# A change to a kernel

A Trainium2 kernel in Tile. Each change is traced through the code before it is run; then its result is given, and at the end why.

## The inputs

From the reference program:

~~~python
D_MODEL = 2048
BATCH = 1
SEQ = 512
DEPTH = 1
FOX_HEAD_DIM = 128
FOX_WIDTH = D_MODEL // 2
FOX_HEADS = FOX_WIDTH // FOX_HEAD_DIM
RWKV_HEAD_DIM = 64
RWKV_WIDTH = D_MODEL // 2
RWKV_HEADS = RWKV_WIDTH // RWKV_HEAD_DIM
DECAY_LORA = max(32, int(round(D_MODEL ** 0.5 * 1.8 / 32)) * 32)
AAA_LORA = max(32, int(round(D_MODEL ** 0.5 * 1.8 / 32)) * 32)
Q_BLOCK = 128
RMS_EPS = 1e-6
GN_EPS = 64e-5
L2_EPS = 1e-12
FOX_SIZES = (FOX_WIDTH, FOX_WIDTH, FOX_WIDTH, FOX_WIDTH, FOX_HEADS)
RWKV_SIZES = (RWKV_WIDTH, RWKV_WIDTH, RWKV_WIDTH, RWKV_WIDTH, DECAY_LORA, AAA_LORA)
FOX_COLS = sum(FOX_SIZES)
RWKV_COLS = sum(RWKV_SIZES)
IN_COLS = FOX_COLS + RWKV_COLS + 2 * D_MODEL
kernel_name = "fox_rwkv7_gated_parallel_hybrid"
_drawn_inputs = setup_inputs
def setup_inputs(seed: int = 0) -> dict:
    key = jax.random.key(seed)
    ks = jax.random.split(key, 20)
    n = jax.random.normal
    L, D = DEPTH, D_MODEL
    return {
        "x": n(ks[0], (BATCH, SEQ, D), jnp.float32),
        "norm_gain": 1.0 + 0.05 * n(ks[1], (L, D), jnp.float32),
        "w_in": n(ks[2], (L, D, IN_COLS), jnp.float32) * D ** -0.5,
        "fox_forget_bias": 3.0 + 0.5 * n(ks[3], (L, FOX_HEADS), jnp.float32),
        "rwkv_shift_mix": jax.random.uniform(ks[4], (L, RWKV_COLS), jnp.float32),
        "rwkv_w0": jax.random.uniform(ks[5], (L, RWKV_WIDTH), jnp.float32, -6.5, -1.5),
        "rwkv_w2": n(ks[6], (L, DECAY_LORA, RWKV_WIDTH), jnp.float32) * 0.5 * DECAY_LORA ** -0.5,
        "rwkv_a0": 0.1 * n(ks[7], (L, RWKV_WIDTH), jnp.float32),
        "rwkv_a2": n(ks[8], (L, AAA_LORA, RWKV_WIDTH), jnp.float32) * AAA_LORA ** -0.5,
        "rwkv_k_k": 0.85 + 0.05 * n(ks[9], (L, RWKV_WIDTH), jnp.float32),
        "rwkv_k_a": 1.0 + 0.05 * n(ks[10], (L, RWKV_WIDTH), jnp.float32),
        "rwkv_r_k": -0.04 + 0.02 * n(ks[11], (L, RWKV_HEADS, RWKV_HEAD_DIM), jnp.float32),
        "rwkv_ln_w": 1.0 + 0.05 * n(ks[12], (L, RWKV_WIDTH), jnp.float32),
        "rwkv_ln_b": 0.02 * n(ks[13], (L, RWKV_WIDTH), jnp.float32),
        "w_proj_fox": n(ks[14], (L, FOX_WIDTH, D), jnp.float32) * FOX_WIDTH ** -0.5,
        "w_proj_rwkv": n(ks[15], (L, RWKV_WIDTH, D), jnp.float32) * RWKV_WIDTH ** -0.5,
        "w_out": n(ks[16], (L, D, D), jnp.float32) * D ** -0.5,
        "final_norm_gain": 1.0 + 0.05 * n(ks[17], (D,), jnp.float32),
    }
def setup_inputs(seed=0):
    import zlib
    import numpy as np
    out = dict(_drawn_inputs(seed))
    spreads = {}
    factors = {'rwkv_w2': 8.0,
     'rwkv_a0': 6.271,
     'rwkv_k_k': 4.531,
     'rwkv_k_a': 4.337,
     'rwkv_r_k': 4.888,
     'rwkv_ln_w': 4.73,
     'rwkv_ln_b': 8.0}
    for name, (base, spread) in spreads.items():
        noise = np.random.default_rng([zlib.crc32(name.encode()), seed]).standard_normal(out[name].shape)
        drawn = base * np.exp(spread * noise) if base else spread * noise
        out[name] = __import__('jax').numpy.asarray(drawn.astype(out[name].dtype))
    for name, factor in factors.items():
        out[name] = (out[name] * factor).astype(out[name].dtype)
    return out
~~~

## The kernel

This version passes the check below. Parts that the changes do not touch are left out, as marked.

~~~python
import math
from contextlib import ExitStack
import concourse.bass as bass
import concourse.tile as tile
from concourse import mybir
from concourse.masks import make_identity
from concourse._compat import with_exitstack
F32 = mybir.dt.float32
F32R = mybir.dt.float32r
AF = mybir.ActivationFunctionType
ALU = mybir.AluOpType
AX = mybir.AxisListType
PSUM = bass.MemoryType.PSUM
DRAM = bass.MemoryType.DRAM
P = 128
D = 2048
T = 512
KC = D // P
NP = 8
NH = 8
CH = 64
NC = T // CH
LORA = 96
FW = 1024
RW0 = 4 * FW + NH
GA0 = RW0 + 4 * FW + 2 * LORA
GB0 = GA0 + D
RMS_EPS = 1e-6
GN_EPS = 64e-5
L2_EPS = 1e-12
DECAY = math.exp(-0.5)
BIG = 3.0e38
R_MU, R_MUW, R_MUA, R_W0, R_A0, R_KK, R_KA, R_RK, R_LNW, R_LNB = 0, 32, 33, 34, 42, 50, 58, 66, 74, 82
RS = 4
HP = 300
HF = 100
HV = 300
BB = 2
AHEAD = 8
SQ2 = 6
SQ3 = 14
RAWS = 5
LAG = {"in": 3.57, "vt0": 11.25, "vt": 1.47, "sc0": 9.77, "sc": 8.02, "bt": 1.78, "inv": 5.04, "sub": 42.0, "gp": 2.84, "ch": 1.31, "z": 1.2, "sa": 1.6, "st": 2.01, "gn": 3.3, "gv": 1.42, "f0": 4.37, "f1": 2.11, "f2": 11.56, "f3": 3.14, "f4": 4.67, "f5": 16.0, "f6": 1.12}
@with_exitstack
def hybrid_layer(
    ctx: ExitStack,
    tc: tile.TileContext,
    x, norm_gain, w_in, fox_forget_bias, rwkv_shift_mix, rwkv_w0, rwkv_w2, rwkv_a0, rwkv_a2,
    rwkv_k_k, rwkv_k_a, rwkv_r_k, rwkv_ln_w, rwkv_ln_b, w_proj_fox, w_proj_rwkv, w_out,
    final_norm_gain, out,
):
    nc = tc.nc
    V, S, G, PE = nc.vector, nc.scalar, nc.gpsimd, nc.tensor
    x = x[0]
    out = out[0]
    w_in = w_in[0]
    const = ctx.enter_context(tc.tile_pool(name="const", bufs=1))
    dram = ctx.enter_context(tc.tile_pool(name="dram", bufs=1, space=DRAM))
    hpool = ctx.enter_context(tc.tile_pool(name="hpool", bufs=1, reuse_waits="tile"))
    wpool = ctx.enter_context(tc.tile_pool(name="wpool", bufs=1))
    psm = ctx.enter_context(tc.tile_pool(name="psm", bufs=1, space=PSUM))
    clock = [0.0]
    class Worker:
        def __init__(self, gen, after):
            self.gen, self.after, self.ready, self.done = gen, after, clock[0], False
        def runnable(self):
            return not self.done and all(w is None or w.done for w in self.after)
        def step(self):
            try:
                self.ready = clock[0] + next(self.gen)
            except StopIteration:
                self.done = True
    workers = []
    def spawn(gen, after=(), first=True):
        w = Worker(gen, after)
        workers.insert(0, w) if first else workers.append(w)
        return w
    def step_one(force=False):
        live = [w for w in workers if w.runnable()]
        ready = [w for w in live if w.ready <= clock[0]]
        if not ready and force and live:
            ready = [min(live, key=lambda w: w.ready)]
            clock[0] = max(clock[0], ready[0].ready)
        if ready:
            ready[0].step()
            workers[:] = [w for w in workers if not w.done]
        return bool(ready)
    def drive(main):
        for item in main:
            if item == "wait":
                step_one(force=True)
            while step_one():
                pass
        while workers:
            step_one(force=True)
    def until(cond):
        while not cond():
            yield "wait"
    def mm(out, lhsT, rhs, start=True, stop=True, **kw):
        n = 1
        for d in rhs.shape[1:]:
            n *= d
        if rhs.dtype == F32R:
            clock[0] += max(n, 256) / 2370
        else:
            clock[0] += max(4 * n, {128: 514, 64: 230, 32: 150}.get(lhsT.shape[-1], 514)) / 2370
        PE.matmul(out, lhsT=lhsT, rhs=rhs, start=start, stop=stop, **kw)
    def tr(out, in_):
        clock[0] += 0.107
        PE.transpose(out, in_, ident)
    def ps_mm(name):
        return psm.tile([P, T], F32, tag="mm", bufs=2, name=name)
    def ps_ms(name):
        return psm.tile([P, T], F32, tag="ms", bufs=3, name=name)
    def ps_y(name):
        return psm.tile([P, T], F32, tag="y", bufs=1, name=name)
    def ps_ch(name):
        return psm.tile([P, 2, CH], F32, tag="ch", bufs=2, name=name)
    ctx.enter_context(tc.manual_schedule(engines={mybir.EngineType.PE, mybir.EngineType.SP}))
    ident = const.tile([P, P], F32, name="ident")
    make_identity(nc, ident)
    xload = ExitStack()
    xpool = xload.enter_context(tc.tile_pool(name="xpool", bufs=1))
    start = ExitStack()
    start.enter_context(tc.manual_schedule(engines={mybir.EngineType.Activation, mybir.EngineType.DVE}))
    eps_rms = const.tile([P, 1], F32, name="eps_rms")
    V.memset(eps_rms, RMS_EPS)
    junk = xpool.tile([P, D], F32, name="junk")
    S.activation(junk[:, 0:1], eps_rms, AF.Sqrt)
    grow = xpool.tile([KC, P], F32, name="grow")
    G.dma_start(grow, norm_gain.rearrange("o (r c) -> (o r) c", c=P))
    xts = [xpool.tile([P, D], F32, tag="xt", bufs=4, name=f"x_{tb}") for tb in range(4)]
    def load_x(eng, tb, hf):
        cols = slice(hf * 1024, (hf + 1) * 1024)
        eng.dma_start(xts[tb][:, cols], x[tb * P:(tb + 1) * P, cols])
# ... lines 136 to 138 left out
    prow = xpool.tile([P, P], F32, name="prow")
    V.memset(prow, 0.0)
    flat = lambda a: a.rearrange("o (r c) -> (o r) c", c=P)
    def load_params():
        nc.sync.dma_start(prow[R_MU:R_MU + 32, :], flat(rwkv_shift_mix[:, 0:4 * FW]))
        nc.sync.dma_start(prow[R_MUW:R_MUW + 1, 0:LORA], rwkv_shift_mix[:, 4 * FW:4 * FW + LORA])
        nc.sync.dma_start(prow[R_MUW:R_MUW + 1, LORA:LORA + NH], fox_forget_bias)
        nc.sync.dma_start(prow[R_MUA:R_MUA + 1, 0:LORA], rwkv_shift_mix[:, 4 * FW + LORA:4 * FW + 2 * LORA])
        for r0, src in ((R_W0, rwkv_w0), (R_A0, rwkv_a0), (R_KK, rwkv_k_k), (R_KA, rwkv_k_a),
                        (R_LNW, rwkv_ln_w), (R_LNB, rwkv_ln_b)):
            nc.sync.dma_start(prow[r0:r0 + 8, :], flat(src))
        nc.sync.dma_start(prow[R_RK:R_RK + 8, :], rwkv_r_k.rearrange("o (r e) c -> (o r) (e c)", e=2))
    eps_gn = const.tile([P, 1], F32, name="eps_gn")
    V.memset(eps_gn, GN_EPS)
    hhi = hpool.tile([P, KC, T], F32R, tag="hi", name="hhi")
    hlo = hpool.tile([P, KC, T], F32R, tag="lo", name="hlo")
    sss = [xpool.tile([P, 4], F32, name=f"ss_{tb}") for tb in range(4)]
    def norm_rows(tb, scale=True):
        xt, ss = xts[tb], sss[tb]
        for hf in range(2):
            S.activation(junk[:, 0:1024], xt[:, hf * 1024:(hf + 1) * 1024], AF.Square, accum_out=ss[:, hf:hf + 1])
        V.tensor_tensor(ss[:, 0:1], ss[:, 0:1], ss[:, 1:2], ALU.add)
        S.activation(ss[:, 2:3], ss[:, 0:1], AF.Sqrt, bias=eps_rms, scale=1.0 / D)
        V.reciprocal(ss[:, 3:4], ss[:, 2:3])
        if scale:
            scale_rows(tb)
    def scale_rows(tb):
        xt, ss = xts[tb], sss[tb]
        for q in range(4):
            sl = slice(q * 512, (q + 1) * 512)
            V.tensor_scalar(xt[:, sl], xt[:, sl], ss[:, 3:4], None, ALU.mult)
    def turn(hf, j):
        t = slice(256 * hf, 256 * hf + 256)
        n = j // 2 % 5
        pt = (ps_ms if n < 3 else ps_mm if n < 4 else ps_y)(f"xT_{hf}_{j}")
        for i in range(2):
            for b in range(2):
# ... lines 176 to 182 left out
    HK = 4
# ... lines 184 to 186 left out
    def load_raw(name, srcs, nk, M):
        raw = wpool.tile([P, nk, M], F32, tag="raw", bufs=RAWS, name=f"raw_{name}")
        for off, src in srcs:
            nc.sync.dma_start(raw[:, :, off:off + src.shape[1]], src.rearrange("(k p) m -> p k m", p=P))
        return raw
    def next_piece():
        i = used[0]
        used[0] += 1
        while len(raws) < min(i + (RAWS + 1 if i > 3 else 4), len(pieces)):
            raws.append(load_raw(*pieces[len(raws)]))
        split_pieces(i + (3 if i > 3 else 1))
        got = parts[i]
        parts[i] = None
        return got
    def split_pieces(n):
        while len(parts) < min(n, len(pieces)):
# ... lines 203 to 205 left out
            whi = wpool.tile([P, nk, M], F32R, tag="whi", bufs=4, name=f"whi_{name}")
            wlo = wpool.tile([P, nk, M], F32R, tag="wlo", bufs=4, name=f"wlo_{name}")
# ... lines 208 to 214 left out
    def add_tile(name, srcs, M=P, nk=KC):
        spec[name] = (M, nk)
        for k0 in range(0, nk, HK):
            pieces.append((f"{name}_{k0}", [(o, s[k0 * P:(k0 + HK) * P, :]) for o, s in srcs], HK, M))
    def product(ps, name, hi, lo):
        M, nk = spec[name]
        for k0 in range(0, nk, HK):
            whi, wlo = next_piece()
            for k in range(HK):
                kk = k0 + k
                mm(ps[0:M, :], whi[:, k, :], hi(kk), start=(kk == 0), stop=False)
                yield
                mm(ps[0:M, :], whi[:, k, :], lo(kk), start=False, stop=False)
                yield
                mm(ps[0:M, :], wlo[:, k, :], hi(kk), start=False, stop=(kk == nk - 1))
                yield
    def u_tile(name):
        ps = ps_mm(f"u_{name}")
        yield from product(ps, name, lambda k: hhi[:, k, :], lambda k: hlo[:, k, :])
        return ps
# ... lines 235 to 240 left out
    def add_unit(kind, i):
        if kind == "rw":
            for nm, blk in (("k", 1), ("r", 0), ("z", 3), ("v", 2)):
                c0 = RW0 + blk * FW + i * P
                add_tile(f"{nm}{i}", [(0, w_in[:, c0:c0 + P])])
        else:
            for nm, blk in (("q", 0), ("k", 1), ("v", 2), ("z", 3)):
                c0 = blk * FW + i * P
                add_tile(f"f{nm}{i}", [(0, w_in[:, c0:c0 + P])])
    for u in units:
        add_unit(*u)
    WIN = 3
# ... lines 253 to 270 left out
    gcol = xpool.tile([P, KC], F32, name="gcol")
# ... lines 272 to 277 left out
    MW = LORA + NH
    for hf in range(2):
        t = slice(256 * hf, 256 * hf + 256)
        for j in range(0, KC + AHEAD, 2):
# ... lines 282 to 294 left out
            for kk in range(j - AHEAD, j - AHEAD + 2):
                whi, wlo = wd_w[kk // 4]
                mm(ps_wd[0:MW, t], whi[:, kk % 4, :], hhi[:, kk, t], start=(kk == 0), stop=False)
                mm(ps_wd[0:MW, t], whi[:, kk % 4, :], hlo[:, kk, t], start=False, stop=False)
                mm(ps_wd[0:MW, t], wlo[:, kk % 4, :], hhi[:, kk, t], start=False, stop=(kk == KC - 1))
            if hf == 1 and j - AHEAD in (4, 8, 12):
                split_pieces(4 + (j - AHEAD) // 4)
    start.close()
    par = const.tile([P, P], F32, name="par")
# ... lines 304 to 306 left out
    par1m = const.tile([P, 34], F32, name="par1m")
    V.tensor_scalar(par1m, par[:, 0:34], -1.0, 1.0, ALU.mult, ALU.add)
    parh = const.tile([P, 16], F32, name="parh")
    V.tensor_scalar(parh, par[:, R_W0:R_W0 + 16], 0.5, None, ALU.mult)
    parka = const.tile([P, 16], F32, name="parka")
    V.tensor_scalar(parka[:, 0:8], par[:, R_KA:R_KA + 8], 0.5, None, ALU.mult)
    V.tensor_scalar(parka[:, 8:16], par[:, R_KA:R_KA + 8], -0.5, 1.0, ALU.mult, ALU.add)
    xload.close()
    cmask = const.tile([P, P], F32, name="cmask")
    G.memset(cmask, 0.0)
    G.affine_select(out=cmask, in_=cmask, compare_op=ALU.is_ge, fill=BIG, base=0, pattern=[[-1, P]], channel_multiplier=1)
    smask = const.tile([P, P], F32, name="smask")
# ... lines 319 to 325 left out
    fox = fox_stack.enter_context(tc.tile_pool(name="fox", bufs=1, reuse_waits="tile"))
    keep = fox_stack.enter_context(tc.tile_pool(name="keep", bufs=1, reuse_waits="tile"))
    KEEP = ("t0", "a", "t2", "EK")
    rw_stack = ExitStack()
    rw = rw_stack.enter_context(tc.tile_pool(name="rw", bufs=1, reuse_waits="tile"))
    vT = rw.tile([P, CH + T + CH], F32, name="vT")
    G.memset(vT[:, 0:CH], 0.0)
    G.memset(vT[:, CH + T:], 0.0)
    E1s = [rw.tile([P, NC, CH + 1], F32, name=f"E1_{i}") for i in range(2)]
    for t in E1s:
        G.memset(t[:, :, 0:1], 1.0)
    DTs = [rw.tile([P, NC, P], F32, name=f"DT_{i}") for i in range(2)]
    for t in DTs:
        G.memset(t, 0.0)
    bones = const.tile([P, P], F32R, name="bones")
    ones2 = keep.tile([P, T], F32, tag="t0", name="ones2")[:, 0:P]
# ... lines 342 to 345 left out
    def split(hi, lo, a):
        S.copy(hi, a)
        V.tensor_tensor(lo, a, hi.bitcast(F32), ALU.subtract)
    def head_sums(ps, hi, lo):
        mm(ps, bones, hi, start=True, stop=False)
        mm(ps, bones, lo, start=False, stop=True)
    delta = rw.tile([P, 8, 32], mybir.dt.bfloat16, name="delta")
    G.memset(delta, 0.0)
# ... lines 354 to 356 left out
    reset = rw.tile([P, NC, CH], mybir.dt.bfloat16, name="reset")
    G.memset(reset, 1.0)
    G.memset(reset[:, :, 0:1], 0.0)
    def shift(dst, ps, col, M=P):
        mu, mu1 = par[0:M, col:col + 1], par1m[0:M, col:col + 1]
        S.activation(dst[:, 0:1], ps[0:M, 0:1], AF.Copy, scale=mu1)
        S.activation(dst[:, 1:T], ps[0:M, 0:T - 1], AF.Copy, scale=mu)
        V.scalar_tensor_tensor(dst[:, 1:T], ps[0:M, 1:T], mu1, dst[:, 1:T], ALU.mult, ALU.add)
    wds, ads = ([const.tile([LORA, T], F32R, name=f"{n}{i}") for i in "hl"] for n in ("wd", "ad"))
    def three(ps, a, b, start=True, stop=True):
        mm(ps, a[0], b[0], start=start, stop=False)
        mm(ps, a[0], b[1], start=False, stop=False)
        mm(ps, a[1], b[0], start=False, stop=stop)
    wd = keep.tile([LORA, T], F32, tag="t2", name="wd")
    shift(wd, ps_wd, R_MUW, LORA)
    S.activation(wd, wd, AF.Tanh)
    split(*wds, wd)
    F0, F1 = LORA, LORA + NH
    fx = keep.tile([P, T], F32, tag="t0", name="fx")
    S.activation(fx[F0:F1], ps_wd[F0:F1, :], AF.Identity, bias=par[F0:F1, R_MUW:R_MUW + 1])
    fa = keep.tile([P, T], F32, tag="a", name="fa")
# ... lines 378 to 381 left out
    fo = keep.tile([P, 2, T], F32, tag="EK", name="fo")[:, 0, :]
    G.memset(fo[F0:F1], 1.0)
    fc = rw.tile([P, T], F32, tag="t3", name="fc")
    V.tensor_tensor_scan(fc[F0:F1], fo[F0:F1], fx[F0:F1], 0.0, ALU.mult, ALU.add)
    c_dram = dram.tile([NH, T], F32, name="c_dram")
    G.dma_start(c_dram, fc[F0:F1])
    oa_d = dram.tile([NH, P, T], F32, name="oa_d")
    ob_d = dram.tile([NP, P, T], F32, name="ob_d")
    def tt(eng, o, a, b, op=ALU.mult):
        eng.tensor_tensor(o, a, b, op)
    def c3(a):
        return a.rearrange("p (c t) -> p c t", t=CH)
    hs = [slice(0, 64), slice(64, 128)]
    free = {}
    made, zs = {}, {}
    def rwkv_prep(p, r, k):
        def w(tag, shape=(P, T), n=None, bufs=1, dt=F32):
            return (keep if tag in KEEP else rw).tile(list(shape), dt, tag=tag, name=f"{n or tag}_{p}", bufs=bufs)
        def col(base):
            return par[:, base + p:base + p + 1]
        v = vT[:, CH:CH + T]
        E1, DT = E1s[p % 2], DTs[p % 2]
        lora = w("W", (LORA, 2, P), n="lora")
        nc.sync.dma_start(lora[:, 0, :], rwkv_w2[0][:, p * P:(p + 1) * P])
        nc.sync.dma_start(lora[:, 1, :], rwkv_a2[0][:, p * P:(p + 1) * P])
        lo2 = [w("lora", (LORA, 2, P), dt=F32R, n="lora_h"), w("Wt", (LORA, 2, P), dt=F32R, n="lora_l")]
        split(*lo2, lora)
        ksq = w("t2", n="ksq")
        S.activation(ksq, k, AF.Square, scale=col(R_KK))
        khi, klo = w("t3", n="khi", dt=F32R), w("t0", n="klo", dt=F32R)
        split(khi, klo, ksq)
        yield LAG["in"]
        psk = ps_ms(f"kn_{p}")
        head_sums(psk, khi, klo)
        ps = ps_ms(f"lw_{p}")
        three(ps, [l[:, 0, :] for l in lo2], wds)
        t0 = w("t0", n="tz")
        S.activation(t0, ps, AF.Tanh, bias=parh[:, p:p + 1], scale=0.5)
        V.tensor_scalar(t0, t0, -0.5 * DECAY, -0.5 * DECAY, ALU.mult, ALU.add)
        V.tensor_tensor_scan(t0, reset.rearrange("p c t -> p (c t)"), t0, 0.0, ALU.mult, ALU.add)
        S.activation(E1[:, :, 1:CH + 1], c3(t0), AF.Exp)
        EK = w("EK", (P, 2, T))
        E2, kp = EK[:, 0, :], EK[:, 1, :]
        S.activation(E2, t0, AF.Exp, scale=-1.0)
        ps = ps_ms(f"la_{p}")
        three(ps, [l[:, 1, :] for l in lo2], ads)
        a = w("a")
        S.activation(a, ps, AF.Tanh, bias=parh[:, 8 + p:9 + p], scale=0.5)
        S.activation(kp, a, AF.Identity, bias=parka[:, 8 + p:9 + p], scale=parka[:, p:p + 1])
        G.tensor_scalar(a, a, 0.5, 0.5, ALU.mult, ALU.add)
        tt(V, kp, kp, k)
        t3 = w("t3", n="kn")
        S.activation(t3, psk, AF.Sqrt)
        V.tensor_scalar(t3, t3, L2_EPS, None, ALU.max)
        for q4 in range(RS):
            sl = slice(q4 * T // RS, (q4 + 1) * T // RS)
            V.reciprocal(t3[:, sl], t3[:, sl])
        kk = t3
        V.scalar_tensor_tensor(kk, k, col(R_KK), t3, ALU.mult, ALU.mult)
        AR = w("AR", (P, NC, 2 * CH), bufs=2)
        V.scalar_tensor_tensor(AR[:, :, 0:CH], c3(kk), -1.0, E1[:, :, 0:CH], ALU.mult, ALU.mult)
        tt(V, AR[:, :, CH:], c3(r), E1[:, :, 1:CH + 1])
        BK = w("BK", (P, NC, 2 * CH))
        tt(G, kk, kk, a)
        for q in range(2):
            h = hs[q]
            tt(V, BK[h, :, 64 - 64 * q:128 - 64 * q], c3(kp)[h], c3(E2)[h])
        for q in range(2):
            h = hs[q]
            tt(V, BK[h, :, 64 * q:64 * q + 64], c3(kk)[h], c3(E2)[h])
        t2 = w("t2", n="rkk")
        V.scalar_tensor_tensor(t2, r, col(R_RK), kp, ALU.mult, ALU.mult)
        rhi, rlo = w("t0", n="rhi", dt=F32R), w("t3", n="rlo", dt=F32R)
        split(rhi, rlo, t2)
        free["rk"] = p
        yield LAG["vt0"]
        while free.get("vin", -1) < p:
            yield 1.0
        SV, AV = w("SV", (P, NC, 2, CH), bufs=2), w("AV", (P, NC, 2, CH), bufs=2)
        for w0 in (0, 4, 8):
            ps = ps_ms(f"vt_{p}_{w0}").rearrange("p (c t) -> p c t", c=4)
            n = min(4, 9 - w0)
            for i in range(n):
                tr(ps[:, i, :], vT[:, (w0 + i) * CH:(w0 + i) * CH + P])
            n0 = min(n, 8 - w0)
            if n0 > 0:
                S.copy(SV[64:128, w0:w0 + n0, 0, :], ps[64:128, 0:n0, 0:64])
            s1 = 1 if w0 == 0 else 0
            S.copy(SV[0:64, w0 + s1 - 1:w0 + n - 1, 1, :], ps[0:64, s1:n, 64:128])
            yield LAG["vt"]
        ps = ps_ms(f"bn_{p}")
        head_sums(ps, rhi, rlo)
        bonus = w("bonus", bufs=BB)
        tt(V, bonus, ps, v)
        free["v"] = p
        for q in range(2):
            h = hs[1 - q]
            vm = w(f"vm{q}", (P, NC))
            V.tensor_reduce(vm[h], SV[h, :, q, :], AX.X, ALU.add)
            V.scalar_tensor_tensor(SV[h, :, q, :], vm[h].unsqueeze(2).broadcast_to([64, NC, CH]), -1.0 / 64,
                                   SV[h, :, q, :], ALU.mult, ALU.add)
            G.tensor_copy(AV[h, :, q, :], SV[h, :, q, :])
            G.memset(SV[hs[q], 0, q, :], 0.0)
        yield LAG["sc0"]
        while free.get("chain", -1) < p - 2:
            yield 1.0
        Gm = w("G", (P, NC, 2, 2, CH), bufs=2)
        mask4 = smask.rearrange("p (k t) -> p k t", k=2)[:, None].broadcast_to([P, 4, 2, CH])
        for hf in range(2):
            cs = slice(4 * hf, 4 * hf + 4)
            pss = [ps_ms(f"sc_{p}_{hf}_{q}").rearrange("p (c t) -> p c t", c=4) for q in range(2)]
            for c in range(4):
                for q in range(2):
                    h = hs[q]
                    mm(pss[q][:, c, :], BK[h, 4 * hf + c, :], AR[h, 4 * hf + c, :])
            for q in range(2):
                tt(V, Gm[:, cs, :, q, :], pss[q].rearrange("p c (k t) -> p c k t", k=2), mask4)
            yield LAG["sc"]
        l_d = dram.tile([32, 32, 32], F32, tag="l_d", bufs=2, name=f"l_d_{p}")
        for q in range(2):
            for b in range(2):
                o = 64 * q + 32 * b
                nc.sync.dma_start(l_d[16 * q + 8 * b:16 * q + 8 * b + 8].rearrange("c s t -> s c t"),
                                  Gm[o:o + 32, :, 0, q, 32 * b:32 * b + 32])
        Lt = w("EK", (P, 32, 32), n="Lt")
        for g in range(4):
            nc.sync.dma_start(Lt[32 * g:32 * g + 32], l_d)
        V.memset(Lt.rearrange("p s t -> p (s t)")[:, 0:1024:33], 1.0)
        W = w("W", (P, 8, 32))
        V.tensor_copy(W, delta)
        tmp = w("Wt", (P, 8, 32))
        for i in range(1, 32):
            tt(V, tmp[:, :, 0:i + 1], W[:, :, 0:i + 1],
               Lt[:, 0:i + 1, i].unsqueeze(1).broadcast_to([P, 8, i + 1]))
            V.tensor_reduce(W[:, :, i], tmp[:, :, 0:i + 1], AX.X, ALU.add)
        free["rw"] = p
        yield LAG["sub"]
        w_d = dram.tile([32, 4, 256], F32, tag="w_d", bufs=2, name=f"w_d_{p}")
        for g in range(4):
            nc.sync.dma_start(w_d[:, g, :], W[32 * g:32 * g + 32].rearrange("p a b -> p (a b)"))
        w_d4 = w_d.rearrange("b g (j i) -> (g j) b i", i=32)
        W1 = w("W", (P, NC, 32), n="W1")
        for q in range(2):
            nc.sync.dma_start(W1[64 * q:64 * q + 32], w_d4[:, 16 * q:16 * q + 8, :])
        for q in range(2):
            for b in range(2):
                o = 64 * q + 32 * b
                nc.sync.dma_start(DT[o:o + 32, :, o:o + 32], w_d4[:, 16 * q + 8 * b:16 * q + 8 * b + 8, :])
        A1 = w("Wt", (P, NC, 32), n="A1")
        for q in range(2):
            h = slice(64 * q, 64 * q + 32)
            V.transpose(A1[h].rearrange("p a b -> p (a b)"), W1[h].rearrange("p a b -> p (a b)"))
        yield LAG["inv"]
        while free.get("chain", -1) < p - 1:
            yield 1.0
        BT = w("BT", (P, NC, P))
        for hf in range(2):
            ps = ps_ms(f"bt_{p}_{hf}")
            for c in range(4):
                tr(ps[:, c * P:(c + 1) * P], BK[:, 4 * hf + c, :])
            S.copy(BT[:, 4 * hf:4 * hf + 4, :], ps.rearrange("p (c t) -> p c t", c=4))
            yield LAG["bt"]
        gp = ps_ms(f"gp_{p}").rearrange("p (c t) -> p c t", t=32)
        for c in range(NC):
            for q in range(2):
                h = slice(64 * q, 64 * q + 32)
                h2 = slice(64 * q + 32, 64 * q + 64)
                mm(gp[h2, c, :], Gm[h, c, 0, q, 32:64], A1[h, c, :], tile_position=(64 * q, 64 * q + 32))
        GP = w("W", (P, NC, 32), n="GP")
        for q in range(2):
            h2 = slice(64 * q + 32, 64 * q + 64)
            (V.tensor_copy if q else S.copy)(GP[h2], gp[h2, 0:NC, :])
        yield LAG["gp"]
        dp = ps_ms(f"dp_{p}").rearrange("p (c t) -> p c t", t=32)
        for c in range(NC):
            for q in range(2):
                h = slice(64 * q, 64 * q + 32)
                h2 = slice(64 * q + 32, 64 * q + 64)
                mm(dp[h, c, :], GP[h2, c, :], DT[h2, c, h2], tile_position=(64 * q + 32, 64 * q))
        for q in range(2):
            h = slice(64 * q, 64 * q + 32)
            (V.tensor_copy if q else S.copy)(DT[h, :, 64 * q + 32:64 * q + 64], dp[h, 0:NC, :])
            S.copy(Gm[hs[q], :, 0, q, :], AR[hs[q], :, 0:CH])
        made[p] = (AR, BT, DT, SV, AV, Gm, E1, bonus)
    def rwkv_chain(p):
        def w(tag, shape=(P, T), n=None, bufs=1, dt=F32):
            return (keep if tag in KEEP else rw).tile(list(shape), dt, tag=tag, name=f"{n or tag}_{p}", bufs=bufs)
        def col(base):
            return par[:, base + p:base + p + 1]
        AR, BT, DT, SV, AV, Gm, E1, bonus = made.pop(p)
        yield LAG["ch"]
        for c in range(NC):
            with tc.high_priority(offset=HP):
                zp = ps_ch(f"z_{p}_{c}")
                mm(zp, Gm[:, c, 0].rearrange("p q t -> p (q t)"), SV[:, c])
                zt = w("zt", (P, CH), bufs=2)
                V.tensor_copy(zt[hs[0]], zp[hs[0], 0, :])
                S.copy(zt[hs[1]], zp[hs[1], 1, :])
                pre = w("pre", (P, CH))
                if c < NC - 1:
                    for q in range(2):
                        S.activation(pre[hs[q]], SV[hs[q], c, q, :], AF.Copy, scale=E1[hs[q], c, CH:CH + 1])
            yield LAG["z"]
            with tc.high_priority(offset=HP):
                sa = ps_ch(f"sa_{p}_{c}")
                mm(sa[:, 0, :], DT[:, c, :], zt)
                V.tensor_copy(AV[hs[0], c, 0, :], sa[hs[0], 0, :])
                S.copy(AV[hs[1], c, 1, :], sa[hs[1], 0, :])
            yield LAG["sa"]
            if c < NC - 1:
                with tc.high_priority(offset=HP):
                    st = ps_ch(f"st_{p}_{c}")
                    mm(st, BT[:, c, :], AV[:, c])
                    for q in range(2):
                        V.scalar_tensor_tensor(SV[hs[q], c + 1, q, :], st[hs[q], q, :], E1[hs[q], c, CH:CH + 1],
                                               pre[hs[q]], ALU.mult, ALU.add)
                yield LAG["st"]
        y = psm.tile([P, NC, CH], F32, tag="y", bufs=1, name=f"y_{p}")
        for c in range(NC):
            for q in range(2):
                mm(y[hs[q], c, :], SV[hs[q], c, q, :], AR[hs[q], c, CH:], start=(c == 0), stop=False,
                   skip_group_check=True)
        for c in range(NC):
            for q in range(2):
                mm(y[hs[q], c, :], AV[:, c, q, :], Gm[:, c, 1, q, :], start=False, stop=(c == NC - 1),
                   skip_group_check=True)
        yield LAG["st"]
        free["chain"] = p
        z = zs.pop(p)
        with tc.high_priority(offset=HV):
            yf = y.rearrange("p c t -> p (c t)")
            ysq = ps_ms(f"ysq_{p}")
            S.activation(ysq, yf, AF.Square)
            yhi, ylo = w("y", n="yhi", dt=F32R), w("y2", n="ylo", dt=F32R)
            split(yhi, ylo, ysq)
        yield LAG["gv"]
        ps = ps_ms(f"yv_{p}")
        head_sums(ps, yhi, ylo)
        t3 = w("y2", n="ysd")
        S.activation(t3, ps, AF.Sqrt, bias=eps_gn, scale=1.0 / 64)
        for q4 in range(RS):
            sl = slice(q4 * T // RS, (q4 + 1) * T // RS)
            V.reciprocal(t3[:, sl], t3[:, sl])
        t2 = w("y")
        tt(V, t2, yf, t3)
        S.activation(t2, t2, AF.Identity, bias=col(R_LNB), scale=col(R_LNW))
        tt(V, t2, t2, bonus, ALU.add)
        t3 = w("y2", n="zt")
        S.activation(t3, z, AF.Tanh, scale=0.5)
        V.scalar_tensor_tensor(z, t3, 1.0, z, ALU.add, ALU.mult)
        V.scalar_tensor_tensor(t2, t2, 0.5, z, ALU.mult, ALU.mult)
        G.dma_start(ob_d[p], t2)
    SCALE = 1.0 / math.sqrt(P)
    def fox_head(h, ins):
        def w(tag, shape=(P, T), n=None, bufs=1):
            return fox.tile(list(shape), F32, tag=tag, name=f"{n or tag}_{h}", bufs=bufs)
        q, k, v, z = ins
        cb = w("fcb")
        nc.sync.dma_start(cb, c_dram[h:h + 1, :].broadcast_to([P, T]))
        yield LAG["f0"]
        pT = [w(f"fpT{b}", (P, T - b * P)) for b in range(4)]
        st = w("fst", (P, 4, 4))
        prs = [None] * 4
        def logits(i):
            with tc.high_priority(offset=HF):
                n = (i + 1) * P
                ps = ps_ms(f"fl_{h}_{i}")
                three(ps[:, 0:n], [a[:, i * P:n] for a in q], [a[:, 0:n] for a in k])
                prs[i] = pr = w("fpr", n=f"pr{i}", bufs=2)
                V.scalar_tensor_tensor(pr[:, 0:n], ps[:, 0:n], SCALE, cb[:, 0:n], ALU.mult, ALU.subtract)
                tt(V, pr[:, i * P:n], pr[:, i * P:n], cmask, ALU.subtract)
                V.tensor_reduce(st[:, i, 0:1], pr[:, 0:n], AX.X, ALU.max)
                V.tensor_scalar(st[:, i, 1:2], st[:, i, 0:1], -1.0, None, ALU.mult)
                S.activation(pr[:, 0:n], pr[:, 0:n], AF.Exp, bias=st[:, i, 1:2], accum_out=st[:, i, 2:3])
                V.reciprocal(st[:, i, 3:4], st[:, i, 2:3])
                S.activation(pr[:, 0:n], pr[:, 0:n], AF.Copy, scale=st[:, i, 3:4])
        def probs(i):
            with tc.high_priority(offset=HF):
                n = (i + 1) * P
                ps = ps_ms(f"fpt_{h}_{i}")
                for b in range(i + 1):
                    tr(ps[:, b * P:(b + 1) * P], prs[i][:, b * P:(b + 1) * P])
                for b in range(i + 1):
                    S.copy(pT[b][:, (i - b) * P:(i - b + 1) * P], ps[:, b * P:(b + 1) * P])
        logits(0)
        logits(1)
        yield LAG["f1"]
        ps = ps_ms(f"fvt_{h}")
        for b in range(4):
            tr(ps[:, b * P:(b + 1) * P], v[:, b * P:(b + 1) * P])
        vt = v
        S.copy(vt, ps)
        yield LAG["f2"]
        probs(0)
        logits(2)
        yield LAG["f3"]
        probs(1)
        logits(3)
        yield LAG["f4"]
        probs(2)
        yield LAG["f5"]
        probs(3)
        yield LAG["f6"]
        ps = ps_ms(f"fo_{h}")
        for b in range(4):
            mm(ps[:, b * P:], vt[:, b * P:(b + 1) * P], pT[b], start=(b == 0), stop=(b == 3))
        V.scalar_tensor_tensor(z, ps, 0.5, z, ALU.mult, ALU.mult)
        G.dma_start(oa_d[h], z)
    def fox_unit(i):
        yield from until(lambda: free.get("fox", -1) >= i - 1)
        ins = [[fox.tile([P, T], F32R, tag=f"f{nm}{x}", name=f"f{nm}{x}_{i}") for x in "hl"] for nm in "qk"]
        ins += [fox.tile([P, T], F32, tag=f"f{nm}", name=f"f{nm}_{i}") for nm in "vz"]
        for nm, dst in zip("qkvz", ins):
            ps = yield from u_tile(f"f{nm}{i}")
            if nm == "z":
                S.activation(dst, ps, AF.Tanh, scale=0.5)
                V.scalar_tensor_tensor(dst, dst, 1.0, ps, ALU.add, ALU.mult)
            elif nm == "v":
                S.copy(dst, ps)
            else:
                split(*dst, ps)
        def run(i=i, ins=ins):
            yield from fox_head(i, ins)
            free["fox"] = i
        spawn(run(), first=False)
    def stage1():
        ps = yield from u_tile("ad")
        ad = keep.tile([LORA, T], F32, tag="t2", name="ad")
        shift(ad, ps, R_MUA, LORA)
        split(*ads, ad)
        prep = chain = chain2 = None
        ins = {}
        for kind, i in units:
            if kind == "rw":
                for nm, blk in (("k", 1), ("r", 0), ("z", 3), ("v", 2)):
                    ps = yield from u_tile(f"{nm}{i}")
                    if nm == "k":
                        yield from until(lambda: free.get("rk", -1) >= i - 1)
                    if nm == "v":
                        yield from until(lambda: free.get("v", -1) >= i - 1)
                        dst = vT[:, CH:CH + T]
                    else:
                        dst = rw.tile([P, T], F32, tag=nm, bufs=2 if nm == "z" else 1, name=f"{nm}_{i}")
                        ins[nm] = dst
                    shift(dst, ps, R_MU + blk * 8 + i)
                    if nm == "r":
                        prep = spawn(rwkv_prep(i, ins["r"], ins["k"]), after=[prep, chain2])
                        chain2 = chain
                        chain = spawn(rwkv_chain(i), after=[prep, chain])
                    if nm == "z":
                        zs[i] = dst
                free["vin"] = i
            else:
                yield from fox_unit(i)
        yield from until(lambda: free.get("rw", -1) == 7)
        mg_stack = ExitStack()
        parts = {}
        def branch(br, src):
            ohi, olo = [], []
            for i in range(8):
                if br == 0:
                    o = mg.tile([P, T], F32, tag="oraw", bufs=4, name=f"oraw_{br}_{i}")
                    nc.sync.dma_start(o, src[i])
                else:
                    o = raw1[i]
                hi = mg.tile([P, T], F32R, tag="osp", bufs=16, name=f"ohi_{br}_{i}")
                S.copy(hi, o)
                lo = mg.tile([P, T], F32R, tag="osp", bufs=16, name=f"olo_{br}_{i}")
                V.tensor_tensor(lo, o, hi.bitcast(F32), ALU.subtract)
                ohi.append(hi)
                olo.append(lo)
            parts[br] = (ohi, olo)
        sgs = {}
        raw1 = []
        for n in range(len(merge) + WIN):
            if n == WIN:
                yield from fox_unit(7)
            if n < len(merge):
                br, j = merge[n][0:2]
                ps = yield from u_tile(f"g{br}_{j}")
                sgs[n] = keep.tile([P, T], F32, tag=KEEP[n % 4], name=f"sg_{br}_{j}")
                S.activation(sgs[n], ps, AF.Tanh, scale=0.5)
            if n >= WIN:
                br, j = merge[n - WIN][0:2]
                if n == WIN:
                    yield from until(lambda: chain.done)
                    rw_stack.close()
                    mg = mg_stack.enter_context(tc.tile_pool(name="mg", bufs=1, reuse_waits="tile"))
                    m_all = mg.tile([P, KC, T], F32, name="m_all")
                    branch(0, ob_d)
                if n - WIN == KC // 2:
                    yield from until(lambda: free["fox"] == 7)
                    raw1 = [fox.tile([P, T], F32, tag=t, name=f"raw1_{t}")
                            for t in ("fqh", "fql", "fkh", "fkl", "fv", "fz", "fcb", "fpT0")]
# ... lines 776 to 779 left out
                ohi, olo = parts[br]
                sg = sgs.pop(n - WIN)
                ps = ps_mm(f"p{br}_{j}")
                yield from product(ps, f"p{br}_{j}", lambda k: ohi[k], lambda k: olo[k])
                if br == 0:
                    V.scalar_tensor_tensor(m_all[:, j, :], sg, 1.0, ps, ALU.add, ALU.mult)
                else:
                    V.scalar_tensor_tensor(sg, sg, 1.0, ps, ALU.add, ALU.mult)
                    tt(V, m_all[:, j, :], m_all[:, j, :], sg, ALU.add)
        mhi = hpool.tile([P, KC, T], F32R, tag="hi", name="mhi")
        mlo = hpool.tile([P, KC, T], F32R, tag="lo", name="mlo")
# ... lines 791 to 799 left out
    fin = ctx.enter_context(tc.tile_pool(name="fin", bufs=1, reuse_waits="tile"))
    gain2 = fin.tile([P, D], F32, name="gain2")
    G.dma_start(gain2, final_norm_gain.unsqueeze(0).broadcast_to([P, D]))
    xo = []
    for tb in range(4):
        t = fin.tile([P, D], F32, tag="xo", bufs=4, name=f"xo_{tb}")
        G.dma_start(t, x[tb * P:(tb + 1) * P, :])
        xo.append(t)
    fst = fin.tile([P, 4, 8], F32, name="fst2")
    def banks(n):
        if n % 2 == 0:
            return [ps_mm(f"o_{n}_0"), ps_mm(f"o_{n}_1"), ps_ms(f"o_{n}_2"), ps_ms(f"o_{n}_3")]
        return [ps_ms(f"o_{n}_0"), psm.tile([P, T], F32, tag="y", bufs=1, name=f"o_{n}_1"),
                psm.tile([P, T], F32, tag="ch", bufs=2, name=f"o_{n}_2"),
                psm.tile([P, T], F32, tag="ch", bufs=2, name=f"o_{n}_3")]
    def out_mm(ps, t, kk, whi, wlo):
        ts = slice(t * P, (t + 1) * P)
        mm(ps, mhi[:, kk, ts], whi, start=(kk == 0), stop=False)
        mm(ps, mhi[:, kk, ts], wlo, start=False, stop=False)
        mm(ps, mlo[:, kk, ts], whi, start=False, stop=(kk == KC - 1))
    def residual(ps, t, n):
        o = xo[t][:, n * 512:(n + 1) * 512]
        tt(V, o, ps, o, ALU.add)
        junk = fin.tile([P, 512], F32, tag="junk", bufs=2, name=f"fj_{n}_{t}")
        S.activation(junk, o, AF.Square, accum_out=fst[:, t, n:n + 1])
        if n < 3:
            tt(G, o, o, gain2[:, n * 512:(n + 1) * 512])
        if n == 2:
            V.tensor_reduce(fst[:, t, 4:5], fst[:, t, 0:3], AX.X, ALU.add)
            V.tensor_scalar(fst[:, t, 5:6], fst[:, t, 4:5], 1.0 / D, RMS_EPS, ALU.mult, ALU.add)
    late = []
    def load_late(k):
        raw = load_raw(f"l{k}", [(0, out_rows(k, 3))], 1, 512)
        hi = fin.tile([P, 1, 512], F32R, name=f"lhi_{k}")
        S.copy(hi, raw)
        lo = fin.tile([P, 1, 512], F32R, name=f"llo_{k}")
        V.tensor_tensor(lo, raw, hi.bitcast(F32), ALU.subtract)
        late.append((hi, lo))
    for n in range(4):
        pss = banks(n)
        for kk in range(KC if n < 3 else KC // 2):
# ... lines 841 to 867 left out
_INS = ['x', 'norm_gain', 'w_in', 'fox_forget_bias', 'rwkv_shift_mix', 'rwkv_w0', 'rwkv_w2', 'rwkv_a0', 'rwkv_a2',
        'rwkv_k_k', 'rwkv_k_a', 'rwkv_r_k', 'rwkv_ln_w', 'rwkv_ln_b', 'w_proj_fox', 'w_proj_rwkv', 'w_out',
        'final_norm_gain']
_OUTS = [((1, 512, 2048), 'float32')]
def kernel(**inputs):
# ... lines 873 to 879 left out
    for name in _INS:
        a = _np.ascontiguousarray(inputs[name])
        arrays[f"in_{name}_dram"] = a
        args.append(nc.dram_tensor(f"in_{name}_dram", a.shape, _mybir.dt.from_np(a.dtype), kind="ExternalInput").ap())
    for i, (shape, dtype) in enumerate(_OUTS):
        dt = _mybir.dt.from_np(_np.dtype(dtype))
        args.append(nc.dram_tensor(f"out_{i}_dram", shape, dt, kind="ExternalOutput").ap())
# ... lines 887 to 892 left out
~~~

## The check

Each version is built for the chip and then run in the instruction-level simulator with its race detector on. The run must end, and the outputs must be finite and agree with the reference within bounds. A version can fail by a data race, a semaphore race, a deadlock, NaN or inf, wrong values, a read of memory that it has not written, or a refusal by the build. The simulator fills memory that was never written with NaN and refuses most reads of bytes that still belong to an earlier tile. Tile gives a tile its slot at its first write; tiles of one tag take their slots in the order in which the code first writes them, while other ready work may be reordered; a deadlock over slots is found when the kernel is built.

## Change 1, to the kernel above

~~~diff
--- before.py
+++ after.py
@@ -39,8 +39,8 @@
 AHEAD = 8
 SQ2 = 6
 SQ3 = 14
-RAWS = 5
-LAG = {"in": 3.57, "vt0": 11.25, "vt": 1.47, "sc0": 9.77, "sc": 8.02, "bt": 1.78, "inv": 5.04, "sub": 42.0, "gp": 2.84, "ch": 1.31, "z": 1.2, "sa": 1.6, "st": 2.01, "gn": 3.3, "gv": 1.42, "f0": 4.37, "f1": 2.11, "f2": 11.56, "f3": 3.14, "f4": 4.67, "f5": 16.0, "f6": 1.12}
+RAWS = 4
+LAG = {"in": 3.57, "vt0": 11.25, "vt": 1.47, "sc0": 5.0, "sc": 8.02, "bt": 1.78, "inv": 5.04, "sub": 42.0, "gp": 2.84, "ch": 1.31, "z": 1.2, "sa": 1.6, "st": 2.01, "gn": 3.3, "gv": 1.42, "f0": 4.37, "f1": 2.11, "f2": 11.56, "f3": 3.14, "f4": 4.67, "f5": 16.0, "f6": 1.12}
 @with_exitstack
 def hybrid_layer(
     ctx: ExitStack,
@@ -61,8 +61,8 @@
     psm = ctx.enter_context(tc.tile_pool(name="psm", bufs=1, space=PSUM))
     clock = [0.0]
     class Worker:
-        def __init__(self, gen, after):
-            self.gen, self.after, self.ready, self.done = gen, after, clock[0], False
+        def __init__(self, gen, after, rank):
+            self.gen, self.after, self.ready, self.done, self.rank = gen, after, clock[0], False, rank
         def runnable(self):
             return not self.done and all(w is None or w.done for w in self.after)
         def step(self):
@@ -71,9 +71,10 @@
             except StopIteration:
                 self.done = True
     workers = []
-    def spawn(gen, after=(), first=True):
-        w = Worker(gen, after)
-        workers.insert(0, w) if first else workers.append(w)
+    def spawn(gen, after=(), rank=9):
+        w = Worker(gen, after, rank)
+        workers.append(w)
+        workers.sort(key=lambda w: w.rank)
         return w
     def step_one(force=False):
         live = [w for w in workers if w.runnable()]
@@ -394,17 +395,19 @@
     hs = [slice(0, 64), slice(64, 128)]
     free = {}
     made, zs = {}, {}
-    def rwkv_prep(p, r, k):
+    def rwkv_front(p, r, k):
         def w(tag, shape=(P, T), n=None, bufs=1, dt=F32):
             return (keep if tag in KEEP else rw).tile(list(shape), dt, tag=tag, name=f"{n or tag}_{p}", bufs=bufs)
         def col(base):
             return par[:, base + p:base + p + 1]
         v = vT[:, CH:CH + T]
-        E1, DT = E1s[p % 2], DTs[p % 2]
-        lora = w("W", (LORA, 2, P), n="lora")
+        E1 = E1s[p % 2]
+        while free.get("bk", -1) < p - 1:
+            yield 1.0
+        lora = w("lora", (LORA, 2, P))
         nc.sync.dma_start(lora[:, 0, :], rwkv_w2[0][:, p * P:(p + 1) * P])
         nc.sync.dma_start(lora[:, 1, :], rwkv_a2[0][:, p * P:(p + 1) * P])
-        lo2 = [w("lora", (LORA, 2, P), dt=F32R, n="lora_h"), w("Wt", (LORA, 2, P), dt=F32R, n="lora_l")]
+        lo2 = [w("lora_h", (LORA, 2, P), dt=F32R), w("lora_l", (LORA, 2, P), dt=F32R)]
         split(*lo2, lora)
         ksq = w("t2", n="ksq")
         S.activation(ksq, k, AF.Square, scale=col(R_KK))
@@ -441,14 +444,7 @@
         AR = w("AR", (P, NC, 2 * CH), bufs=2)
         V.scalar_tensor_tensor(AR[:, :, 0:CH], c3(kk), -1.0, E1[:, :, 0:CH], ALU.mult, ALU.mult)
         tt(V, AR[:, :, CH:], c3(r), E1[:, :, 1:CH + 1])
-        BK = w("BK", (P, NC, 2 * CH))
         tt(G, kk, kk, a)
-        for q in range(2):
-            h = hs[q]
-            tt(V, BK[h, :, 64 - 64 * q:128 - 64 * q], c3(kp)[h], c3(E2)[h])
-        for q in range(2):
-            h = hs[q]
-            tt(V, BK[h, :, 64 * q:64 * q + 64], c3(kk)[h], c3(E2)[h])
         t2 = w("t2", n="rkk")
         V.scalar_tensor_tensor(t2, r, col(R_RK), kp, ALU.mult, ALU.mult)
         rhi, rlo = w("t0", n="rhi", dt=F32R), w("t3", n="rlo", dt=F32R)
@@ -457,7 +453,7 @@
         yield LAG["vt0"]
         while free.get("vin", -1) < p:
             yield 1.0
-        SV, AV = w("SV", (P, NC, 2, CH), bufs=2), w("AV", (P, NC, 2, CH), bufs=2)
+        SV = w("SV", (P, NC, 2, CH), bufs=2)
         for w0 in (0, 4, 8):
             ps = ps_ms(f"vt_{p}_{w0}").rearrange("p (c t) -> p c t", c=4)
             n = min(4, 9 - w0)
@@ -480,11 +476,22 @@
             V.tensor_reduce(vm[h], SV[h, :, q, :], AX.X, ALU.add)
             V.scalar_tensor_tensor(SV[h, :, q, :], vm[h].unsqueeze(2).broadcast_to([64, NC, CH]), -1.0 / 64,
                                    SV[h, :, q, :], ALU.mult, ALU.add)
-            G.tensor_copy(AV[h, :, q, :], SV[h, :, q, :])
             G.memset(SV[hs[q], 0, q, :], 0.0)
+        made[p] = (AR, kk, kp, E2, SV, E1, bonus)
+    def rwkv_back(p):
+        def w(tag, shape=(P, T), n=None, bufs=1, dt=F32):
+            return (keep if tag in KEEP else rw).tile(list(shape), dt, tag=tag, name=f"{n or tag}_{p}", bufs=bufs)
+        AR, kka, kp, E2, SV, E1, bonus = made.pop(p)
+        DT = DTs[p % 2]
+        BK = w("BK", (P, NC, 2 * CH))
+        for q in range(2):
+            h = hs[q]
+            tt(V, BK[h, :, 64 - 64 * q:128 - 64 * q], c3(kp)[h], c3(E2)[h])
+        for q in range(2):
+            h = hs[q]
+            tt(V, BK[h, :, 64 * q:64 * q + 64], c3(kka)[h], c3(E2)[h])
+        free["bk"] = p
         yield LAG["sc0"]
-        while free.get("chain", -1) < p - 2:
-            yield 1.0
         Gm = w("G", (P, NC, 2, 2, CH), bufs=2)
         mask4 = smask.rearrange("p (k t) -> p k t", k=2)[:, None].broadcast_to([P, 4, 2, CH])
         for hf in range(2):
@@ -503,7 +510,7 @@
                 o = 64 * q + 32 * b
                 nc.sync.dma_start(l_d[16 * q + 8 * b:16 * q + 8 * b + 8].rearrange("c s t -> s c t"),
                                   Gm[o:o + 32, :, 0, q, 32 * b:32 * b + 32])
-        Lt = w("EK", (P, 32, 32), n="Lt")
+        Lt = w("Lt", (P, 32, 32))
         for g in range(4):
             nc.sync.dma_start(Lt[32 * g:32 * g + 32], l_d)
         V.memset(Lt.rearrange("p s t -> p (s t)")[:, 0:1024:33], 1.0)
@@ -514,7 +521,6 @@
             tt(V, tmp[:, :, 0:i + 1], W[:, :, 0:i + 1],
                Lt[:, 0:i + 1, i].unsqueeze(1).broadcast_to([P, 8, i + 1]))
             V.tensor_reduce(W[:, :, i], tmp[:, :, 0:i + 1], AX.X, ALU.add)
-        free["rw"] = p
         yield LAG["sub"]
         w_d = dram.tile([32, 4, 256], F32, tag="w_d", bufs=2, name=f"w_d_{p}")
         for g in range(4):
@@ -534,6 +540,10 @@
         yield LAG["inv"]
         while free.get("chain", -1) < p - 1:
             yield 1.0
+        AV = w("AV", (P, NC, 2, CH))
+        for q in range(2):
+            h = hs[1 - q]
+            G.tensor_copy(AV[h, :, q, :], SV[h, :, q, :])
         BT = w("BT", (P, NC, P))
         for hf in range(2):
             ps = ps_ms(f"bt_{p}_{hf}")
@@ -703,13 +713,13 @@
         def run(i=i, ins=ins):
             yield from fox_head(i, ins)
             free["fox"] = i
-        spawn(run(), first=False)
+        spawn(run())
     def stage1():
         ps = yield from u_tile("ad")
         ad = keep.tile([LORA, T], F32, tag="t2", name="ad")
         shift(ad, ps, R_MUA, LORA)
         split(*ads, ad)
-        prep = chain = chain2 = None
+        front = back = chain = chain2 = None
         ins = {}
         for kind, i in units:
             if kind == "rw":
@@ -725,15 +735,16 @@
                         ins[nm] = dst
                     shift(dst, ps, R_MU + blk * 8 + i)
                     if nm == "r":
-                        prep = spawn(rwkv_prep(i, ins["r"], ins["k"]), after=[prep, chain2])
+                        front = spawn(rwkv_front(i, ins["r"], ins["k"]), after=[front, chain2], rank=2)
+                        back = spawn(rwkv_back(i), after=[front, back], rank=1)
                         chain2 = chain
-                        chain = spawn(rwkv_chain(i), after=[prep, chain])
+                        chain = spawn(rwkv_chain(i), after=[back, chain], rank=0)
                     if nm == "z":
                         zs[i] = dst
                 free["vin"] = i
             else:
                 yield from fox_unit(i)
-        yield from until(lambda: free.get("rw", -1) == 7)
+        yield from until(lambda: free.get("bk", -1) == 7)
         mg_stack = ExitStack()
         parts = {}
         def branch(br, src):
~~~

### Trace

1. The diff, hunk by hunk.
 - `RAWS` 5 to 4 (tag `raw`); lag `sc0` 9.77 to 5.0.
 - `Worker` and `spawn` gain a rank; the list is sorted by it.
 - `rwkv_prep` becomes `rwkv_front`, which spins on `free["bk"]`; tags `lora`, `lora_h`, `lora_l` replace `W`, `lora`, `Wt` for the lora tiles.
 - The BK block leaves the front; AV is no longer made there.
 - `rwkv_back(p)` takes `AR, kk, kp, E2, SV, E1, bonus` from `made`, writes BK, sets `free["bk"]`; the wait on chain `p - 2` is removed.
 - `Lt` moves from tag `EK` to its own; `free["rw"]` is removed.
 - AV is made after the wait on chain `p - 1`, with one buffer.
 - `stage1` spawns front, back and chain; its wait after the `units` loop becomes `bk == 7`.

2. `RAWS = 4`. At i=1 the count limit is 5, so raw 4 takes raw 0's slot; piece 0 was split at i=0. At i=3 raw 6 takes raw 2's slot, split at i=2. At i=4 raw 8 takes raw 4's slot; the `wd` loop calls `split_pieces` up to 7 before that. In steady state raw i+4 takes raw i's slot, and call i-1 split through piece i+1. Each wait points to earlier code. The bodies of `split_pieces` and the early loads are partly left out.

3. Space. One raw tile is 4*128*4 = 2048 B, so `wpool` loses 2 KiB. In `rw`: two more 1 KiB lora tags (+2048), `Lt` 32*32*4 = +4096, AV one buffer fewer, 8*2*64*4 = -4096. The net over both pools is 0 bytes.

4. Names. The front still defines `v` and `col` and uses both. The back defines `w`, `DT`, `BK` and unpacks the rest; its later body uses `AR`, `SV`, `E1`, `bonus`, `Gm`, `AV`, and no `col`, `r` or `k`. Its last line still writes the eight-tuple to `made[p]`, popped by the chain, which runs after `back`. The front's seven-tuple is popped before that. Names agree.

5. The removed wait on chain `p - 2` guarded Gm (two buffers). At `r_p` the front is spawned after `chain2`, set at `r_{p-1}` to chain p-2. For p=2 that is chain 0, for p=7 chain 5. The back follows the front, so every reader of Gm_{p-2} precedes Gm_p in the code. SV, AR and bonus are covered by the same line.

6. AV with one buffer. AV_p is first written after `free["chain"] >= p - 1`, which is set after the y matmuls that read AV_{p-1}. Coverage: the copies fill `[hs[1], :, 0]` and `[hs[0], :, 1]`, the chain fills `[hs[0], c, 0]` and `[hs[1], c, 1]` before `mm(st, ...)` reads chunk c. At the first `st`, c=0, all of chunk 0 is written. The copy does not read the memset part of SV. What GpSimd copies here was last written by the DVE, not by a Pool instruction, so the Q7 core warning does not bite.

7. EK holds E2 and kp, now read in the back. The next EK_{p+1} is written by front p+1 after `free["bk"] >= p`, so after the BK writes in the code. The merge's `sg` tiles in KEEP tags wait for `bk == 7`. Lt no longer shares EK.

8. Is `kk` still alive when the back reads it? `kk` is the `t3` tile named `kn`. The front then still runs `rhi, rlo = w("t0", ...), w("t3", n="rlo", ...)` and splits into it, with `t3` at one buffer. So rlo_p cannot take its slot until the BK operations, later in the code, have read kk_p. DVE and ACT are hand-ordered only until `start.close()`; afterwards PE and SP alone are. BK needs kp, E2, kk and a BK slot, none of which depends on rlo. Other ready work may be reordered, so the DVE can do the four BK operations while rlo waits. For p=0 the BK slot is free, and no PE work behind `bn_0` is needed. The crossing resolves there.

9. For p >= 1, BK has one buffer: BK_p needs the `bt_{p-1}` transposes, on hand-ordered PE. If `bn_p` (reading rlo_p) precedes `bt_{p-1}` on PE, the loop closes: bn_p, rlo_p, kk_p's release, BK_p, bt_{p-1}, bn_p. Which is emitted first? Let V0 be the clock when unit rw0 ends. Front 0 ends near V0+6; sc0 gives +11; the two sc halves (8 matmuls, 1.74 each, lag 8.02) +31; `sub` +73; `inv` +78; the second `bt_0` about +81 to +84.
   `bn_1` follows `vin = 1` by three vt lags, 4.4. Each `u_tile` is 48*512/2370 = 10.4. With one fox unit between rw0 and rw1, V1 is at least V0+83 plus worker time, roughly +95, and bn_1 near +100, after bt_0. With adjacent rw units V1 would be near +42 to +50 and the loop would close.

10. The list `units` is left out. Its fox members are 0 to 6, since `fox_unit(7)` is called in the merge, against eight rw units: 15 units, which fits strict alternation but does not prove it. A middle trip, p=4: chain 3 starts near V3+89 and ends near V3+140; V4 is about V3+105, so bt_4 at V4+82 is not held by the wait on chain 3, and bn_5 comes near V4+110. Last trip, p=7: bn_7 against bt_6 has the same distance. The margin is over 10 in clock units.

11. The spin on `bk` and the main waits: `rk >= i-1` needs front i-1, which needs back i-2 past BK, which needs front i-2 and back i-3, both from earlier units. The main loop forces workers while waiting, so generation ends. PSUM tag `ms`: each worker step uses at most three live tiles, each evacuated by non-PE work of that step.

12. Weighing. No unwritten read, space overrun or missing name appears. The riskiest new access is the back's read of kk after rlo claims `t3`; it closes only because DVE order is free after `start.close()` and bt_{p-1} is emitted before bn_p, which rests on interleaved units. If that fails, the build meets a deadlock over slots. The forecast leans to a pass, with deadlock the clear alternative.

Verdict before the run: it passes the check (chance of passing: 54 in 100).

### Result

The version deadlocked.

~~~text
DeadlockException: Deadlock detected!
Tile rlo_1_1371 (needed by I-1373, InstTensorTensor from kernel.py::349) is waiting for a slot of tag 't3' of pool 'rw' (bufs=1); all of that tag's slots are held by kn_1_1356.
Tile BK_1_1822 (needed by I-1823, InstTensorTensor from kernel.py::392) is waiting for a slot of tag 'BK' of pool 'rw' (bufs=1); all of that tag's slots are held by BK_0_1061.
Tile SV_2_2707 (needed by I-2780, InstMemset from kernel.py::479) is waiting for a slot of tag 'SV' of pool 'rw' (bufs=2); all of that tag's slots are held by SV_0_1007, SV_1_1511.
Tile whi_fk0_4_1590 (needed by I-1592, InstActivation from kernel.py::212) is waiting for a slot of tag 'whi' of pool 'wpool' (bufs=4); all of that tag's slots are held by whi_fk0_0_1572, whi_fq0_12_1541, whi_fq0_4_1477, whi_fq0_8_1505.
Tile AV_1_2635 (needed by I-2636, InstTensorCopy from kernel.py::546) is waiting for a slot of tag 'AV' of pool 'rw' (bufs=1); all of that tag's slots are held by AV_0_1730.
Tile raw_fv0_4_1627 (needed by I-1628, InstDMACopy from kernel.py::191) is waiting for a slot of tag 'raw' of pool 'wpool' (bufs=4); all of that tag's slots are held by raw_fk0_12_1588, raw_fk0_4_1539, raw_fk0_8_1570, raw_fv0_0_1609.
If the tiles on a line above must be live at the same time, raise bufs= for their tag or give some of them another tag.
  line 898, in kernel: with _tile.TileContext(nc) as tc:
~~~

## Trying a fix

Step 9 found it: `rlo_1_1371` waits for `t3` held by `kn_1_1356`, whose reads in the back need `BK_1_1822`, held by `BK_0_1061` until `bt_0`, queued behind `bn_1`. Moving `kk` into the back caused it. `rlo` needs another slot; tag `a` is already spent.

~~~diff
--- before.py
+++ after.py
@@ -448,5 +448,5 @@
         t2 = w("t2", n="rkk")
         V.scalar_tensor_tensor(t2, r, col(R_RK), kp, ALU.mult, ALU.mult)
-        rhi, rlo = w("t0", n="rhi", dt=F32R), w("t3", n="rlo", dt=F32R)
+        rhi, rlo = w("t0", n="rhi", dt=F32R), w("a", n="rlo", dt=F32R)
         split(rhi, rlo, t2)
         free["rk"] = p
~~~

The last reader of `a` is `tt(G, kk, kk, a)`, before `rlo` and independent of BK, so `bn_1` can run before `bt_0`. The next `a` follows `bn` in code. Both tiles take 2048 bytes, so space is unchanged. The next `t3` tile comes after `bk` is set. The remaining risk is a crossing hidden so far, such as `z_2` emitted well before the tail of chain 0; left-out `units` decides that. A pass is more likely. Chance of passing: 77 in 100.

The patched version passed the check.

The run confirms that rlo on tag `a` ends the deadlock, and the feared `z_2` crossing, which rested on the left-out `units`, did not stop it; the patched version was not run on a chip. The patch cures the fault and adds no space. It adds no wait that was not there: the next `a` tile is written from a PSUM tile (`la`, or after front 7 the merge's gate product) whose matmuls already stand behind `head_sums(ps, rhi, rlo)` on PE. No part of the change is lost, and the printed code shows no second place to mend.

## Why change 1 failed

A slot of a one-buffer tag passes on only when the last reader of its tile is done, and PE runs in the order of the code. So no reader of the old tile may need PE work that stands behind PE work which needs the new one. This follows from the slot rule in the check and from `tc.manual_schedule`. Before the change the BK products preceded `rlo` within one generator, and `prep` followed the whole previous `prep`.

On a chip. The build stops while the instructions are being ordered, so no program exists and nothing reaches a chip.

The trace in hindsight. Steps 8 and 9 found the whole ring; step 9 then judged it open with "bt_0 about +81 to +84" against "bn_1 near +100". The clock sum took one fox unit between rw0 and rw1, and step 10 leaned on alternation. The message speaks against that: kn_1 has id 1356 and the first fox unit's whi_fq0_4 has 1477, so the r product of rw1 was emitted before fox unit 0, and rw0 and rw1 are likely adjacent. For adjacent units step 9 itself says that the loop would close.

The sum also passed over that `bn_1` and the transposes are ordered by nothing but lags and unit spacing: no `free` flag puts `bt_{p-1}` before `bn_p`. The front waits on `bk`, set before BT, and on `vin`, neither of which puts it behind BT. The ids SV_1 at 1511 and AV_0 at 1730 show that front 1 was past its wait on `vin`, three short `vt` lags from `bn_1`, before back 0 wrote AV and BT.

Step 8's "The crossing resolves there" holds for p=0, which is all that it claims. Step 12 should have ranked an order resting on lags alone as an open deadlock. The patched version no longer depends on that order.

To carry over. When a tile's last reader moves into a later generator, check every later tile of its one-buffer tag in the first generator; if only estimated lags keep the ring from closing and no flag orders the PE work, count a deadlock as possible.
